# A change to a kernel

A Trainium2 kernel in Tile. Each change is traced through the code before it is run; then its result is given, and at the end why.

## The reference

~~~python
import math
import jax, jax.numpy as jnp
from jax import lax
import numpy as np
D_MODEL = 1024
BATCH = 1
SEQ = 512
DEPTH = 2
FOX_HEADS = 8
FOX_HEAD_DIM = 64
DIFF_HEADS = 4
DIFF_HEAD_DIM = 64
DIFF_V_DIM = 2 * DIFF_HEAD_DIM
FOX_WIDTH = FOX_HEADS * FOX_HEAD_DIM
DIFF_WIDTH = DIFF_HEADS * DIFF_V_DIM
MIX_WIDTH = FOX_WIDTH + DIFF_WIDTH
D_FF = 2816
Q_BLOCK = 128
ROPE_THETA = 10000.0
NORM_EPS = 1e-5
FFN_RES_WEIGHT = 0.5
IN_SPLITS = [FOX_WIDTH, FOX_WIDTH, FOX_WIDTH, FOX_HEADS,
             2 * DIFF_HEADS * DIFF_HEAD_DIM, 2 * DIFF_HEADS * DIFF_HEAD_DIM, DIFF_WIDTH]
IN_COLS = int(sum(IN_SPLITS))
IN_OFFSETS = [int(v) for v in np.cumsum(IN_SPLITS)[:-1]]
kernel_name = "hymba_fox_diffattn_macaron"
def _rmsnorm(x, gain):
    x32 = x.astype(jnp.float32)
    y = x32 * lax.rsqrt(jnp.mean(x32 * x32, axis=-1, keepdims=True) + NORM_EPS)
    return (y * gain.astype(jnp.float32)).astype(x.dtype)
def _swiglu(h, w_gate_up, w_down):
    g, u = jnp.split(h @ w_gate_up, 2, axis=-1)
    return (jax.nn.silu(g) * u) @ w_down
def _rope_tables(seq, dim):
    inv_freq = 1.0 / (ROPE_THETA ** (jnp.arange(0, dim, 2, dtype=jnp.float32) / dim))
    pos = jnp.arange(seq, dtype=jnp.float32)
    freqs = pos[:, None] * inv_freq[None, :]
    emb = jnp.concatenate([freqs, freqs], axis=-1)
    return jnp.cos(emb), jnp.sin(emb)
def _apply_rope(t, cos, sin):
    t32 = t.astype(jnp.float32)
    t1, t2 = jnp.split(t32, 2, axis=-1)
    rot = jnp.concatenate([-t2, t1], axis=-1)
    return (t32 * cos + rot * sin).astype(t.dtype)
def _causal_block_attention(q_f, k_f, v_f, cum_f, q_d, k_d, v_d, lam):
    B, Hf, S, Df = q_f.shape
    Hd, Dh = q_d.shape[1], q_d.shape[-1]
    Dv = v_d.shape[-1]
    nb = S // Q_BLOCK
    qf_blk = jnp.moveaxis(q_f.reshape(B, Hf, nb, Q_BLOCK, Df), 2, 0)
    cf_blk = jnp.moveaxis(cum_f.reshape(B, Hf, nb, Q_BLOCK), 2, 0)
    qd_blk = jnp.moveaxis(q_d.reshape(B, Hd, 2, nb, Q_BLOCK, Dh), 3, 0)
    k_pos = jnp.arange(S)
    scale_f = Df ** -0.5
    scale_d = Dh ** -0.5
    def one_block(args):
        qf, cf, qd, blk = args
        q_pos = blk * Q_BLOCK + jnp.arange(Q_BLOCK)
        causal = k_pos[None, :] <= q_pos[:, None]
        s_f = jnp.einsum('bhqd,bhkd->bhqk', qf, k_f).astype(jnp.float32) * scale_f
        s_f = s_f + cf[..., :, None] - cum_f[..., None, :]
        s_f = jnp.where(causal, s_f, -jnp.inf)
        p_f = jax.nn.softmax(s_f, axis=-1)
        o_f = jnp.einsum('bhqk,bhkd->bhqd', p_f.astype(v_f.dtype), v_f)
        s_d = jnp.einsum('bhcqd,bhckd->bhcqk', qd, k_d).astype(jnp.float32) * scale_d
        s_d = jnp.where(causal, s_d, -jnp.inf)
        p_d = jax.nn.softmax(s_d, axis=-1)
        a_d = p_d[:, :, 0] - lam * p_d[:, :, 1]
        o_d = jnp.einsum('bhqk,bhkd->bhqd', a_d.astype(v_d.dtype), v_d)
        return o_f, o_d
    o_f, o_d = lax.map(one_block, (qf_blk, cf_blk, qd_blk, jnp.arange(nb)))
    o_f = jnp.moveaxis(o_f, 0, 2).reshape(B, Hf, S, Df)
    o_d = jnp.moveaxis(o_d, 0, 2).reshape(B, Hd, S, Dv)
    return o_f, o_d
def _hybrid_mixer(h, w_in, forget_bias, lq1, lk1, lq2, lk2, subln, w_out, lambda_init):
    B, S, _ = h.shape
    proj = h @ w_in
    fq, fk, fv, ff, dq, dk, dv = jnp.split(proj, IN_OFFSETS, axis=-1)
    to_heads_f = lambda t: t.reshape(B, S, FOX_HEADS, FOX_HEAD_DIM).transpose(0, 2, 1, 3)
    q_f, k_f, v_f = to_heads_f(fq), to_heads_f(fk), to_heads_f(fv)
    log_f = jax.nn.log_sigmoid((ff + forget_bias).astype(jnp.float32))
    cum_f = jnp.cumsum(log_f.transpose(0, 2, 1), axis=-1)
    to_heads_d = lambda t: t.reshape(B, S, DIFF_HEADS, 2, DIFF_HEAD_DIM).transpose(0, 2, 3, 1, 4)
    cos, sin = _rope_tables(S, DIFF_HEAD_DIM)
    q_d = _apply_rope(to_heads_d(dq), cos, sin)
    k_d = _apply_rope(to_heads_d(dk), cos, sin)
    v_d = dv.reshape(B, S, DIFF_HEADS, DIFF_V_DIM).transpose(0, 2, 1, 3)
    lam = (jnp.exp(jnp.sum(lq1.astype(jnp.float32) * lk1.astype(jnp.float32)))
           - jnp.exp(jnp.sum(lq2.astype(jnp.float32) * lk2.astype(jnp.float32)))
           + lambda_init)
    o_f, o_d = _causal_block_attention(q_f, k_f, v_f, cum_f, q_d, k_d, v_d, lam)
    o_d = _rmsnorm(o_d, subln) * (1.0 - lambda_init)
    o_f = o_f.transpose(0, 2, 1, 3).reshape(B, S, FOX_WIDTH)
    o_d = o_d.transpose(0, 2, 1, 3).reshape(B, S, DIFF_WIDTH)
    return jnp.concatenate([o_f, o_d], axis=-1) @ w_out
def setup_inputs(seed: int = 0) -> dict:
    key = jax.random.key(seed)
    ks = jax.random.split(key, 20)
    nrm = lambda k, shape, fan_in: jax.random.normal(k, shape, jnp.float32) * fan_in ** -0.5
    gain = lambda k, shape: 1.0 + 0.02 * jax.random.normal(k, shape, jnp.float32)
    return {
        "x": jax.random.normal(ks[0], (BATCH, SEQ, D_MODEL), jnp.float32),
        "ffn1_norm": gain(ks[1], (DEPTH, D_MODEL)),
        "ffn1_w_gate_up": nrm(ks[2], (DEPTH, D_MODEL, 2 * D_FF), D_MODEL),
        "ffn1_w_down": nrm(ks[3], (DEPTH, D_FF, D_MODEL), D_FF),
        "mix_norm": gain(ks[4], (DEPTH, D_MODEL)),
        "w_in": nrm(ks[5], (DEPTH, D_MODEL, IN_COLS), D_MODEL),
        "forget_bias": jax.random.uniform(ks[6], (DEPTH, FOX_HEADS), jnp.float32, 1.0, 4.0),
        "lambda_q1": 0.1 * jax.random.normal(ks[7], (DEPTH, DIFF_HEAD_DIM), jnp.float32),
        "lambda_k1": 0.1 * jax.random.normal(ks[8], (DEPTH, DIFF_HEAD_DIM), jnp.float32),
        "lambda_q2": 0.1 * jax.random.normal(ks[9], (DEPTH, DIFF_HEAD_DIM), jnp.float32),
        "lambda_k2": 0.1 * jax.random.normal(ks[10], (DEPTH, DIFF_HEAD_DIM), jnp.float32),
        "diff_subln": gain(ks[11], (DEPTH, DIFF_V_DIM)),
        "w_out": nrm(ks[12], (DEPTH, MIX_WIDTH, D_MODEL), MIX_WIDTH),
        "ffn2_norm": gain(ks[13], (DEPTH, D_MODEL)),
        "ffn2_w_gate_up": nrm(ks[14], (DEPTH, D_MODEL, 2 * D_FF), D_MODEL),
        "ffn2_w_down": nrm(ks[15], (DEPTH, D_FF, D_MODEL), D_FF),
        "final_norm": gain(ks[16], (D_MODEL,)),
    }
def reference(x, ffn1_norm, ffn1_w_gate_up, ffn1_w_down, mix_norm, w_in, forget_bias,
              lambda_q1, lambda_k1, lambda_q2, lambda_k2, diff_subln, w_out,
              ffn2_norm, ffn2_w_gate_up, ffn2_w_down, final_norm):
    for layer in range(DEPTH):
        lambda_init = 0.8 - 0.6 * math.exp(-0.3 * layer)
        x = x + FFN_RES_WEIGHT * _swiglu(_rmsnorm(x, ffn1_norm[layer]),
                                         ffn1_w_gate_up[layer], ffn1_w_down[layer])
        x = x + _hybrid_mixer(_rmsnorm(x, mix_norm[layer]), w_in[layer], forget_bias[layer],
                              lambda_q1[layer], lambda_k1[layer], lambda_q2[layer],
                              lambda_k2[layer], diff_subln[layer], w_out[layer], lambda_init)
        x = x + FFN_RES_WEIGHT * _swiglu(_rmsnorm(x, ffn2_norm[layer]),
                                         ffn2_w_gate_up[layer], ffn2_w_down[layer])
    return _rmsnorm(x, final_norm)
_drawn_inputs = setup_inputs
def setup_inputs(seed=0):
    import zlib
    import numpy as np
    out = dict(_drawn_inputs(seed))
    spreads = {}
    factors = {'ffn1_norm': 4.097,
     'lambda_q2': 4.713,
     'diff_subln': 16.326,
     'ffn2_norm': 5.817,
     'final_norm': 8.139,
     'mix_norm': 2.762}
    for name, (base, spread) in spreads.items():
        noise = np.random.default_rng([zlib.crc32(name.encode()), seed]).standard_normal(out[name].shape)
        drawn = base * np.exp(spread * noise) if base else spread * noise
        out[name] = __import__('jax').numpy.asarray(drawn.astype(out[name].dtype))
    for name, factor in factors.items():
        out[name] = (out[name] * factor).astype(out[name].dtype)
    return out
~~~

## The kernel

This version passes the check below. Parts that the changes do not touch are left out, as marked.

~~~python
import math
from contextlib import ExitStack
import concourse.bass as bass
import concourse.tile as tile
from concourse import mybir
from concourse._compat import with_exitstack
F32 = mybir.dt.float32
F32R = mybir.dt.float32r
BF16 = mybir.dt.bfloat16
AF = mybir.ActivationFunctionType
ALU = mybir.AluOpType
AX = mybir.AxisListType
P = 128
S = 512
D = 1024
KT = D // P
KP = KT // 2
FF = 2816
DEPTH = 2
FOX_H = 8
# ... lines 21 to 27 stand in the diff
TARGET = [128, 238, 290, 344, 393, 490, 497, 522, 525, 552, 560, 590, 604, 616]
CHUNKS = (512, 512, 256, 512, 512, 512)
COL0 = [sum(CHUNKS[:i]) for i in range(len(CHUNKS))]
BLOCKS = ("11", "12", "21", "22")
B11, B21, B22, T1, T2, T3, T4 = range(7)
# ... lines 33 to 39 stand in the diff
def trunk(ctx, tc, xT, x, gains, gain_row, w_gu, w_dn, w_in, w_ff, w_out, fbias, lams, subln, consts, rope, out):
    nc = tc.nc
    act, dve, pool, pe, sp = nc.scalar, nc.vector, nc.gpsimd, nc.tensor, nc.sync
    const = ctx.enter_context(tc.tile_pool(name="const", bufs=1))
    sb = ctx.enter_context(tc.tile_pool(name="sb", bufs=1))
    sm = ctx.enter_context(tc.tile_pool(name="sm", bufs=4))
    ps = ctx.enter_context(tc.tile_pool(name="ps", bufs=1, space=bass.MemoryType.PSUM))
    dram = ctx.enter_context(tc.tile_pool(name="dram", bufs=2, space=bass.MemoryType.DRAM))
    turn = {}
    def nxt(key, n):
        i = turn.get(key, 0)
        turn[key] = i + 1
        return i % n
    def psum(tag, name=None):
        return ps.tile([P, S], F32, tag=tag, name=name or f"ps_{tag}", bufs=3 if tag == "a" else 5)
    def home(tag, shape, dt, name):
# ... lines 56 to 145 stand in the diff
        PARTS += [("u", c), ("d", c - 1)]
    PARTS.append(("d", NCH - 1))
    def part_order(kind, c):
        if kind == "u":
            return FIRST if c == 0 else STEADY
        return FINAL if c == NCH - 1 else STEADY
    xt_ = [None] * KP
    len_x = list(range(KP)) * DEPTH
    OUT_K = (4, 5, 6, 7, 0, 1, 2)
    for n in range(2 * DEPTH):
        l = n // 2
        if n % 2 == 1:
            for i in range(24 + len(OUT_K)):
                k = OUT_K[i - 24] if i >= 24 else None
                tag = MIX[i % 3] if i < 24 else None if k >= 4 else MIX[(i - 28) % 3]
                stream.append(plain(w_in[l, i] if i < 24 else w_out[l, k], f"R{(i + 1) % 3}", tag))
# ... lines 162 to 182 stand in the diff
        tag, w = ready.pop(0)
        now[0] = None if keep else tag
        return w
    gains_sb = const.tile([P, 7, KT], F32, name="gains_sb")
    ngains = const.tile([P, 7, KT], F32, name="ngains")
# ... lines 188 to 191 left out
    act.dma_start(out=gains_sb, in_=gains)
    act.activation(out=zero, in_=zero, func=AF.Silu)
    warm_ps = psum("b")
# ... lines 195 to 200 left out
    ones = const.tile([P, P], F32R, name="ones")
# ... lines 202 to 205 left out
    xs = [const.tile([P, D], F32, name=f"x{t}") for t in range(NB)]
    def first_consts():
        sp.dma_start(out=ident, in_=consts[:, 0:P])
        stage = home("s2", [P, 1024], F32, "stage")
        sp.dma_start(out=stage[:, 0:3 * P], in_=consts[:, P:4 * P])
# ... lines 211 to 214 left out
        pool.memset(eps_t, EPS)
        sp.dma_start(out=subln_sb, in_=subln)
        sp.dma_start(out=fb_sb, in_=fbias.partition_broadcast(P))
        for j in range(2):
            pool.memset(rf(pt3[j][:, 0:P]), 0.0)
    def refine(y, v, t):
        dve.tensor_tensor(out=t, in0=v, in1=y, op=ALU.mult)
        dve.tensor_tensor(out=t, in0=t, in1=y, op=ALU.mult)
        dve.tensor_scalar(out=t, in0=t, scalar1=-0.5, scalar2=1.5, op0=ALU.mult, op1=ALU.add)
# ... lines 224 to 254 stand in the diff
            o = e * S + half * 256
            hi, lo = xt_[kp][:, o:o + 256], xt_[kp][:, 2 * S + o:2 * S + o + 256]
            act.activation(out=hi, in_=src[:, e], func=AF.Copy, scale=g)
            dve.scalar_tensor_tensor(out=lo, in0=src[:, e], scalar=g, in1=rf(hi), op0=ALU.mult, op1=ALU.subtract)
    bt = {}
    def form_tiles(i, name):
        return home(f"XA{i}", [P, 2, 4, 256], F32R, name), home(f"XB{i}", [P, 2, 3, 256], F32R, name)
    def form(xf, f, ts):
        t, i = (xf[0], f) if f < 4 else (xf[1], f - 4)
        return t[:, 0, i, ts], t[:, 1, i, ts]
    def form_split(t, ws, i0, i1):
        split(ws, t[:, 0, i0:i1], t[:, 1, i0:i1])
    def prep_forms(n, half, kp, src=None):
        src = turn_x(half, kp) if src is None else src
        g = [gains_sb[:, n, 2 * kp + e:2 * kp + e + 1] for e in range(2)]
        ng = ngains[:, n, 2 * kp:2 * kp + 1]
        if half == 0:
            b = bt[kp] = t_tile([P, 2, 256], F32, "bt", kp)
            for e in range(2):
                act.activation(out=b[:, e], in_=src[:, e], func=AF.Copy, scale=g[e])
            xt_[kp] = form_tiles(kp, f"xf{kp}")
            form_split(xt_[kp][0], b, 0, 2)
            return
        b = bt.pop(kp)
        w = home(f"w{kp % 2}", [P, 5, 256], F32, "ws")
        act.activation(out=w[:, 0], in_=src[:, 1], func=AF.Copy, scale=g[1])
        dve.scalar_tensor_tensor(out=w[:, 1], in0=src[:, 0], scalar=ng, in1=b[:, 0], op0=ALU.mult, op1=ALU.add)
        dve.scalar_tensor_tensor(out=w[:, 3], in0=src[:, 0], scalar=ng, in1=w[:, 0], op0=ALU.mult, op1=ALU.add)
        rest(w, b[:, 1])
        form_split(xt_[kp][0], w[:, 0:2], 2, 4)
        form_split(xt_[kp][1], w[:, 2:5], 0, 3)
    def rest(w, b21):
        dve.scalar_tensor_tensor(out=w[:, 2], in0=w[:, 1], scalar=-1.0, in1=w[:, 0], op0=ALU.mult, op1=ALU.subtract)
        dve.scalar_tensor_tensor(out=w[:, 4], in0=w[:, 2], scalar=-1.0, in1=b21, op0=ALU.mult, op1=ALU.subtract)
    def mm3(p, lhs, rhs, start, stop, again=False):
        (lh, ll), (rh, rl) = lhs, rhs
# ... lines 291 to 315 stand in the diff
        r = (4 + 4 * c) % 6
        spots = {nm: [(r + 2 * i + p) % 6 for p in range(2)] for i, nm in enumerate(("p1", "p5", "u2"))}
        tl = {nm: [None, None] for nm in spots}
        hs = [[None, None], [None, None]]
        pa = banks("b", "ps_c")
        def keep(nm, p, src):
            t = tl[nm][p] = t_tile([P, S], F32, nm, spots[nm][p])
            act.copy(out=t[:, 0:cols], in_=src[:, 0:cols])
        def done(q, p):
            rc, nr = norm["rc"], norm["nr"]
            t1, t2 = p, 2 + p
            cs = slice(0, cols)
# ... lines 328 to 335 left out
            elif q == "2":
                dve.tensor_tensor(out=w("p1"), in0=own["b"][p][:, cs], in1=w("p1"), op=ALU.add)
                act.activation(out=w("p1"), in_=w("p1"), func=AF.Silu, scale=rc[:, t1:t1 + 1])
            elif q == "7":
                dve.tensor_tensor(out=w("p5"), in0=pa[p][:, cs], in1=w("p5"), op=ALU.add)
            elif q == "3":
                dve.tensor_tensor(out=w("u2"), in0=own["c"][p][:, cs], in1=w("u2"), op=ALU.add)
                norm["mark"] = act.activation(out=w("u2"), in_=w("u2"), func=AF.Silu, scale=rc[:, t2:t2 + 1])
            if q == "4":
                dve.scalar_tensor_tensor(out=w("p1"), in0=pa[p][:, cs], scalar=nr[:, t1:t1 + 1], in1=w("p1"),
                                         op0=ALU.mult, op1=ALU.mult)
                hs[0][p] = w("p1")
            if q == ("3" if order.index("3") > order.index("7") else "7"):
# ... lines 349 to 369 stand in the diff
        for kp in range(CHUNKS[c] // 256):
            def one(kp=kp):
                pj = [psum("ab"[j], "ps_t") for j in range(2)]
                for j in range(2):
                    for e in range(2):
                        for p in range(2):
                            o = (2 * kp + e) * P
                            pe.transpose(pj[j][:, e * 256 + p * P:e * 256 + (p + 1) * P], hs[j][p][:, o:o + P], ident)
                s1, s2 = [p.rearrange("p (e s) -> p e s", e=2) for p in pj]
                b = home(f"b{kp}", [P, 2, 256], F32, "hb")
                act.copy(out=b, in_=s1)
                w = home(f"w{kp}", [P, 5, 256], F32, "ws")
                act.copy(out=w[:, 0], in_=s2[:, 1])
                dve.tensor_tensor(out=w[:, 1], in0=b[:, 0], in1=s2[:, 0], op=ALU.subtract)
                dve.tensor_tensor(out=w[:, 3], in0=w[:, 0], in1=s2[:, 0], op=ALU.subtract)
                rest(w, b[:, 1])
                if where[kp][0] == "X":
                    f = form_tiles(where[kp][1], "hf")
                    parts = [(f[1], w[:, 2:5], 0, 3), (f[0], w[:, 0:2], 2, 4)]
                else:
                    t = home(where[kp], [P, 2, 7, 256], F32R, "hf")
                    f = t, t[:, :, 4:7]
                    parts = [(t, w, 2, 7)]
                yf.append(f)
                form_split(f[0], b, 0, 2)
                for p in parts:
                    form_split(*p)
            out_.append(one)
        return out_
    def down(c, order, after, yf, x_done):
        pa, own = banks("b", "ps_c"), {}
        kps = CHUNKS[c] // 256
        def upd(t, half, src, scale):
            xc = xs[t][:, half * S:(half + 1) * S]
            dve.scalar_tensor_tensor(out=xc, in0=src, scalar=scale, in1=xc, op0=ALU.mult, op1=ALU.add)
        def done(q, p):
# ... lines 406 to 408 left out
            elif q == "5":
                upd(t2, 1, own["c"][p], -0.5)
            elif q == "6":
                upd(t2, 0, pa[p], 0.5)
            elif q == "2":
                upd(t1, 0, own["b"][p], 0.5)
            elif q == "7":
                upd(t2, 1, pa[p], -0.5)
            elif q == "3":
# ... lines 418 to 452 stand in the diff
        tri_f = home("V1", [P, S], F32, "tri_f")
        side.update(rope=rt, lt=lt, tri_f=tri_f)
        with tc.issue_after(norm["mark"].ins):
            act.dma_start(out=rt, in_=rope)
# ... lines 457 to 464 stand in the diff
            xg.append((xk[:, o:o + S], xk[:, 2 * S + o:3 * S + o]))
        rope_t = [side["rope"][:, i] for i in range(2)]
        lt, tri_f = side["lt"], side["tri_f"]
        wf = lt[:, 6].rearrange("p (k h) -> p k h", h=FOX_H)
        tri = home("V2", [P, S], F32R, "tri")
        pg = [home(f"G{3 + i}", [P, 2048], F32, f"pg{i}") for i in range(2)]
# ... lines 471 to 474 left out
        def pm_tile():
            return pg[nxt("pm", 2)][:, 1280:1792]
# ... lines 477 to 517 left out
        def v_mm():
            pv = [psum(c) for c in V_BANKS]
            for b in range(4):
                wh, wl = next_w(2)
                for kk in range(2):
                    k = 2 * b + kk
                    sl = slice(kk * S, (kk + 1) * S)
                    xh, xl = xg[k]
                    for t in range(NB):
                        ts = slice(t * P, (t + 1) * P)
# ... lines 528 to 557 left out
        def gates():
# ... lines 559 to 573 left out
            m, a, e, r, s2, sr, sn = [zt[:, i] for i in range(7)]
# ... lines 575 to 603 left out
        def split_q(t):
            qkt = [home(f"XB{nxt('qk', KP)}", [P, 3, S], F32R, "qk") for _ in range(2)]
            q1 = [t[:, 2] for t in qkt]
            for m in range(2):
                own = slice(64 * m, 64 * m + 64)
# ... lines 609 to 641 left out
        def proj(name, first=False):
            res, wait = [], []
            for c in range(2):
                wh, wl = next_w(2 if name != ("f", 3) else 1 - c)
                p = psum("a")
                for k in range(KT):
                    sl = slice(k * P, (k + 1) * P)
                    mm3(p, (wh[:, sl], wl[:, sl]), xg[k], k == 0, k == KT - 1)
                    if wait and k == 3:
                        finish_norm()
                        evict(*wait.pop())
                    yield 3
                if first and c == 0:
                    nrm["dg"] = diag()
                    wait.append((name, c, p, res))
                else:
                    evict(name, c, p, res)
            qk[name] = res
        units = [("d", h) for h in range(DIFF_H)] + [("f", h) for h in range(FOX_H)]
# ... lines 661 to 672 left out
        def softmax_step(u, qb):
            kind, h = units[u]
            n = (qb + 1) * P
            st = sm.tile([P, 6], F32, tag="st", name="st", bufs=6)
            if kind == "d":
                q1, kk = qk[("d", h)]
                pm = []
                for m in range(2):
# ... lines 681 to 684 left out
                    act.activation(out=e[:, 0:n], in_=e[:, 0:n], func=AF.Exp, scale=-1.0, bias=st[:, m:m + 1],
                                   accum_out=st[:, 2 + m:3 + m])
# ... lines 687 to 693 left out
            else:
# ... lines 695 to 700 left out
                dve.tensor_tensor_reduce(out=e, in0=p[:, 0:n], in1=cbs[h][:, 0:n], op0=ALU.add, op1=ALU.min,
                                         scale=1.0, scalar=3.0e38, accum_out=st[:, 0:1])
# ... lines 703 to 733 left out
        def pv_step(u, kb):
# ... lines 735 to 738 left out
            th, tl, cols = pts.pop((u, kb))
            hs = slice(h * P, (h + 1) * P)
# ... lines 741 to 752 left out
            if kind == "d":
                o = os_[h // 2][:, h % 2]
                act.copy(out=o, in_=po)
                sq = t_tile([P, S], F32, "osq")
# ... lines 757 to 770 left out
            else:
                if h % 2 == 0:
                    fo["u"] = pm_tile()
                own = slice(64 * (h % 2), 64 * (h % 2) + 64)
# ... lines 775 to 781 left out
        def diff_norm():
# ... lines 783 to 793 left out
            def one(h):
# ... lines 795 to 807 left out
        def out_mm(p, g, half, k, first, last):
            (t, c), (wh, wl) = g, wo[k]
            ts = slice((2 * half + t) * P, (2 * half + t + 1) * P)
            oh, ol = ovt[k]
            sl = slice(c * S, (c + 1) * S)
            mm3(p, (oh[:, ts], ol[:, ts]), (wh[:, sl], wl[:, sl]), first, last)
        def out_add(p, g, half):
            t, c = g
            xc = xs[2 * half + t][:, c * S:(c + 1) * S]
            dve.tensor_tensor(out=xc, in0=p, in1=xc, op=ALU.add)
        po1 = {}
        def out_early():
            for i, k in enumerate(early):
                take_wo(k)
                for g in GROUPS[:3]:
                    if i == 0:
                        po1[g] = psum("a")
# ... lines 825 to 827 left out
            po1[g] = psum("b")
            for i, k in enumerate(early):
                out_mm(po1[g], g, 0, k, i == 0, False)
                yield 3
            take_wo(2)
            for g in GROUPS:
# ... lines 834 to 839 stand in the diff
            wo[3] = split(got, w3[:, 0], w3[:, 1])
            ensure(1)
# ... lines 842 to 845 left out
            po2 = {g: psum("a" if i < 3 else "b") for i, g in enumerate(GR2)}
# ... lines 847 to 849 left out
            for kp in range(KP):
# ... lines 851 to 860 left out
        def run(g):
            for _ in g:
                pass
        early = [4, 5, 6, 7, 0, 1]
        def filler():
# ... lines 866 to 873 left out
            for p_, n in ((proj(("d", 3)), 3), (proj(("f", 0)), 3)):
                for _ in range(n):
                    yield next(p_)
                next(gt)
                yield from p_
            yield from fox_v()
# ... lines 880 to 886 stand in the diff
            while done[0] < n:
                w = next(fill, None)
                if w is None:
                    return
                done[0] += w
        fill_to(LEAD)
        target = [LEAD] + TARGET
        for s in range(4 * len(units) + 5 + LAG):
# ... lines 895 to 910 left out
            if 0 <= v < len(units):
                pv_step(v, kb)
            pace(3)
        while later:
            later.pop(0)()
        run(fill)
# ... lines 917 to 1042 stand in the diff
    c[i, i] = 1.0
    c[:, P:2 * P] = np.where(i[None, :] <= i[:, None], 0.0, 1e30)
    c[:, 2 * P:2 * P + S] = (np.arange(S)[None, :] >= i[:, None]).astype(np.float32)
# ... lines 1046 to 1050 left out
def kernel(**inp):
# ... lines 1052 to 1106 left out
    aps = [nc.dram_tensor(n, v.shape, mybir.dt.from_np(v.dtype), kind="ExternalInput").ap()
           for n, v in arrays.items()]
    aps.append(nc.dram_tensor("out", (S, D), F32, kind="ExternalOutput").ap())
# ... lines 1110 to 1114 left out
~~~

## The check

Each version is built for the chip and then run in the instruction-level simulator with its race detector on. The run must end, and the outputs must be finite and agree with the reference within bounds. A version can fail by a data race, a semaphore race, a deadlock, NaN or inf, wrong values, a read of memory that it has not written, or a refusal by the build. The simulator fills memory that was never written with NaN and refuses most reads of bytes that still belong to an earlier tile. Tile gives a tile its slot at its first write; tiles of one tag take their slots in the order in which the code first writes them, while other ready work may be reordered; a deadlock over slots is found when the kernel is built. The race detector takes semaphore waits and drains, with what follows from them, as order. Queue order serves between TensorE's matmuls and transposes, except in the row-tile case below; on another engine it does not order a compute instruction's write after an earlier compute instruction's read, whatever the distance. It also counts as data races, when nothing orders them, two engines on one PSUM bank and 32-partition quadrant, reads included; two matmuls from different row tiles of one tiling mode into one bank and quadrant; and two Pool instructions in which different Q7 cores both read or both write the same 16 partitions, the cores being counted from each operand's start partition. A wait on an engine's compute instruction covers its earlier compute instructions. Most reads of SBUF or PSUM bytes last written under another tensor's name are refused, padding included.

## Change 1, to the kernel above

~~~diff
--- before.py
+++ after.py
@@ -21,7 +21,7 @@
 DIFF_H = 4
 NB = S // P
 EPS = 1e-5
-WARM = 10
+WARM = 18
 V_BANKS = "aaab"
 LAG = 1
 LEAD = 70
@@ -33,7 +33,7 @@
 XFORM = {"1": B11, "2": B21, "3": B22, "4": T4, "5": T1, "6": T2, "7": T3}
 STEADY = "1562734"
 FIRST = "1256374"
-FINAL = "1267453"
+FINAL = "1265734"
 def rf(t):
     return t.bitcast(F32)
 @with_exitstack
@@ -56,90 +56,105 @@
         return sb.tile(shape, dt, tag=tag, name=name, bufs=1)
     def t_tile(shape, dt, name, i=None):
         return home(f"t{nxt('t', 6) if i is None else i}", shape, dt, name)
+    step = [1024]
     def split(src, hi, lo):
         act.copy(out=hi, in_=src)
         dve.tensor_tensor(out=lo, in0=src, in1=rf(hi), op=ALU.subtract)
+        return hi, lo
+    def split_w(src, hi, lo):
+        w = min(step[0], src.shape[-1])
+        for o in range(0, src.shape[-1], w):
+            split(src[:, o:o + w], hi[:, o:o + w], lo[:, o:o + w])
         return hi, lo
     def ring_tile(tag, cols):
         g = home(tag, [P, 2, 1024], F32R, "wg")
         return g[:, 0, :cols], g[:, 1, :cols]
     def raw_tile(tag, cols, src):
         t = home(tag, [P, 1024], F32, "raw")
-        sp.dma_start(out=t[:, :cols], in_=src)
+        w = min(step[0], cols)
+        for o in range(0, cols, w):
+            sp.dma_start(out=t[:, o:o + w], in_=src[:, o:o + w])
         return t[:, :cols]
     RING = ("G4", "G3", "G2", "G0", "G1")
     MIX = ("G1", "G2", "G0")
     stream = []
-    def forms(order, groups, cols, where, down, ring0):
-        raw, sums = {}, {}
-        def blk(b, h):
-            if (b, h) not in raw:
-                tag, src = where(b, h)
-                raw[b, h] = raw_tile(tag, cols, src)
-            return raw[b, h]
-        def add(out_, a, b):
-            dve.tensor_tensor(out=out_, in0=a, in1=b, op=ALU.add)
-            return out_
-        def five(h):
-            if ("5", h) not in sums:
-                s = home("s0" if down else f"s{h}", [P, 1024], F32, "fs")[:, :cols]
-                sums["5", h] = add(s, blk("21", h), blk("22", h))
-            return sums["5", h]
-        def six(h):
-            if ("6", h) not in sums:
-                s5 = five(h)
-                s = home("s1", [P, 1024], F32, "fs")[:, :cols] if down else s5
-                sums["6", h] = add(s, s5, blk("11", h))
-            return sums["6", h]
-        def source(f, h):
-            if f == "5":
-                return five(h)
+    busy = set()
+    def forms(order, groups, cols, where, ring0):
+        raw = {}
+        keys = [(f, h) for f in order for h in range(groups)]
+        if order == FIRST:
+            keys[:2 * groups] = [(f, h) for h in range(groups) for f in order[:2]]
+        seen = set()
+        last = {"11": ("2", "6"), "12": ("3",), "22": ("4",), "5": ("5", "6"), "7": ("7",)}
+        def get(b, h, must=True):
+            if (b, h) in raw:
+                return raw[b, h]
+            tag = where(b, h)[0]
+            if tag in busy:
+                assert not must, (tag, b, h)
+                return None
+            busy.add(tag)
+            if b in "57":
+                one, two = {"5": ("21", "22"), "7": ("11", "21")}[b]
+                t = raw_tile(tag, cols, where(one, h)[1])
+                pool.dma_start(out=t, in_=where(two, h)[1], accum_op=ALU.add)
+            else:
+                t = raw_tile(tag, cols, where(b, h)[1])
+            raw[b, h] = t
+            return t
+        uses = {"1": "11", "2": "12", "5": "5", "6": "5", "3": "12", "7": "7", "4": "22"}
+        def make(f, h, tag):
+            src = get(uses[f], h)
             if f == "6":
-                return six(h)
-            if f == "3":
-                s = six(h)
-                return add(s, s, blk("12", h))
-            if f == "7":
-                six(h)
-                return add(blk("11", h), blk("11", h), blk("21", h))
-            return blk({"1": "11", "2": "12", "4": "22"}[f], h)
-        uses = {"1": ("11",), "2": ("12",), "5": ("21", "22"), "6": ("11", "21", "22"), "3": ("12",), "7": ("11", "21"),
-                "4": ("22",)}
+                src = get("11", h)
+                dve.tensor_tensor(out=src, in0=get("5", h), in1=src, op=ALU.add)
+            w = split_w(src, *ring_tile(tag, cols))
+            seen.add((f, h))
+            if f in "26" and ("2", h) in seen and ("6", h) in seen:
+                dve.tensor_tensor(out=raw["12", h], in0=raw["12", h], in1=raw["11", h], op=ALU.add)
+            for b, fs in last.items():
+                if f in fs and all((g, h) in seen for g in fs):
+                    busy.discard(where(b, h)[0])
+            return w
         i = ring0
-        for f in order:
-            for h in range(groups):
-                tag = RING[i % 5]
-                i += 1
-                stream.append((tag, lambda f=f, h=h: [blk(b, h) for b in uses[f]],
-                               lambda f=f, h=h, tag=tag: split(source(f, h), *ring_tile(tag, cols))))
+        for f, h in keys:
+            tag = RING[i % 5]
+            i += 1
+            stream.append((tag, 9 if f in "57" else 6, lambda f=f, h=h: get(uses[f], h, False),
+                           lambda f=f, h=h, tag=tag: make(f, h, tag)))
         return i
     def gu_units(n, c, order, i):
         groups = 2 if CHUNKS[c] == 512 else 1
         base = sum(8 if w == 512 else 4 for w in CHUNKS[:c])
-        tags = {("11", 0): "R0", ("11", 1): "R1", ("21", 0): "R2", ("22", 0): "V0", ("21", 1): "V1",
-                ("22", 1): "V2", ("12", 0): "V3", ("12", 1): "V4"}
-        return forms(order, groups, 1024,
-                     lambda b, h: (tags[b, h], w_gu[n, base + BLOCKS.index(b) * groups + h]), False, i)
+        tags = {("11", 0): "R0", ("11", 1): "R1", ("7", 0): "R2", ("22", 0): "V0", ("7", 1): "V1",
+                ("22", 1): "V2", ("12", 0): "V3", ("12", 1): "V4", ("5", 0): "s0", ("5", 1): "s1"}
+        return forms(order, groups, 1024, lambda b, h: (
+            tags.get((b, h)), w_gu[n, base + BLOCKS.index(b) * groups + h] if b in BLOCKS else None), i)
     def dn_units(n, c, order, i):
         cols = CHUNKS[c] // 256 * 512
         base = sum(CHUNKS[:c]) // 256 * 4 * 512
-        tags = {"11": "R0", "21": "R1", "22": "R2", "12": "V0"}
+        tags = {"11": "s2", "7": "R2", "22": "V0", "12": "V3", "5": "s0"}
         def where(b, h):
-            o = base + BLOCKS.index(b) * cols
-            return tags[b], w_dn[n, o * P:(o + cols) * P].rearrange("(p s) -> p s", p=P)
-        return forms(order, 1, cols, where, True, i)
+            src = None
+            if b in BLOCKS:
+                o = base + BLOCKS.index(b) * cols
+                src = w_dn[n, o * P:(o + cols) * P].rearrange("(p s) -> p s", p=P)
+            return tags.get(b), src
+        return forms(order, 1, cols, where, i)
     def plain(src, raw_tag, tag):
         got = []
         def need():
-            if not got:
+            if not got and raw_tag not in busy:
+                busy.add(raw_tag)
                 got.append(raw_tile(raw_tag, 1024, src))
         def make():
             need()
+            busy.discard(raw_tag)
             if tag is None:
                 w = xt_[len_x.pop(0)]
                 return split(got[0], w[:, 0:1024], w[:, 1024:2048])
             return split(got[0], *ring_tile(tag, 1024))
-        return tag, need, make
+        return tag, 3, need, make
     NCH = len(CHUNKS)
     PARTS = [("u", 0)]
     for c in range(1, NCH):
@@ -162,21 +177,22 @@
         r = 0
         for kind, c in PARTS:
             r = (gu_units if kind == "u" else dn_units)(n, c, part_order(kind, c), r)
-    ready = []
+    ready, running = [], []
     pos = [0]
     live = set()
     now = [None]
     def ensure(n):
         while len(ready) < n and pos[0] < len(stream):
-            tag, _, make = stream[pos[0]]
+            tag, _, _, make = stream[pos[0]]
             if tag in live:
                 return
             pos[0] += 1
             if tag is not None:
                 live.add(tag)
             ready.append((tag, make()))
-            for _, need, _ in stream[pos[0]:pos[0] + 2]:
-                need()
+            for i, (_, early, need, _) in enumerate(stream[pos[0]:pos[0] + 9]):
+                if i < early and running:
+                    need()
     def next_w(ahead=4, keep=False):
         live.discard(now[0])
         ensure(1 + ahead)
@@ -224,31 +240,34 @@
         dve.tensor_tensor(out=y, in0=y, in1=t, op=ALU.mult)
     norm = {}
     def squares(half):
-        if half == 0:
+        if "ss" not in norm:
             norm["ss"] = sm.tile([P, NB], F32, tag="ss", name="ss", bufs=2)
         for t in (2 * half, 2 * half + 1):
             sq = home("s2", [P, 1024], F32, "sq")
             act.activation(out=sq, in_=xs[t], func=AF.Square, accum_out=norm["ss"][:, t:t + 1])
-    def rms():
+    def rms(ss=None):
         st = sm.tile([P, 4, NB], F32, tag="nst", name="nst", bufs=2)
         v, t, rc, nr = [st[:, i] for i in range(4)]
-        dve.tensor_scalar(out=v, in0=norm["ss"], scalar1=1.0 / D, scalar2=EPS, op0=ALU.mult, op1=ALU.add)
+        dve.tensor_scalar(out=v, in0=norm.pop("ss") if ss is None else ss, scalar1=1.0 / D, scalar2=EPS,
+                          op0=ALU.mult, op1=ALU.add)
         act.activation(out=rc, in_=v, func=AF.Sqrt)
         dve.reciprocal(out=rc, in_=rc)
         refine(rc, v, t)
         dve.tensor_scalar(out=nr, in0=rc, scalar1=-1.0, scalar2=None, op0=ALU.mult)
         norm["rc"], norm["nr"] = rc, nr
-    def turn_x(half, kp):
-        p = psum("ab"[nxt("turn", 2)], "ps_t")
+    def turn_x(half, kp, tag=None):
+        p = psum(tag or "ab"[nxt("turn", 2)], "ps_t")
         for e in range(2):
             for j in range(2):
                 k = 2 * kp + e
                 pe.transpose(p[:, e * 256 + j * P:e * 256 + (j + 1) * P],
                              xs[2 * half + j][:, k * P:(k + 1) * P], ident)
         return p.rearrange("p (e s) -> p e s", e=2)
+    opened = set()
     def prep_plain(n, half, kp, src=None):
         src = turn_x(half, kp) if src is None else src
-        if half == 0:
+        if kp not in opened:
+            opened.add(kp)
             xt_[kp] = home(f"XA{kp}", [P, 4 * S], F32R, f"XA{kp}")
         for e in range(2):
             g = gains_sb[:, n, 2 * kp + e:2 * kp + e + 1]
@@ -291,25 +310,23 @@
         pe.matmul(p, lh, rh, start=start, stop=False, skip_group_check=again)
         pe.matmul(p, lh, rl, start=False, stop=False, skip_group_check=again)
         pe.matmul(p, ll, rh, start=False, stop=stop, skip_group_check=again)
-    def product(q, units, per, cols, xf, pp, p_done, unit_done):
+    def product(q, h, per, cols, xf, pp, p_done):
         f = XFORM[q]
         start, again = q in "125", q in "6743"
         kps = len(xf)
-        for h in range(units):
-            wh, wl = next_w()
-            for p in range(2):
-                ts = slice(p * P, (p + 1) * P)
-                for i in range(per):
-                    kp = h * per + i
-                    sl = slice(i * cols, (i + 1) * cols)
-                    mm3(pp[p][:, 0:cols], form(xf[kp], f, ts), (wh[:, sl], wl[:, sl]),
-                        start and kp == 0, kp == kps - 1, again)
-                if h == units - 1:
-                    p_done(q, p)
-            unit_done()
+        wh, wl = next_w()
+        for p in range(2):
+            ts = slice(p * P, (p + 1) * P)
+            for i in range(per):
+                kp = h * per + i
+                sl = slice(i * cols, (i + 1) * cols)
+                mm3(pp[p][:, 0:cols], form(xf[kp], f, ts), (wh[:, sl], wl[:, sl]),
+                    start and kp == 0, kp == kps - 1, again)
+            if (h + 1) * per == kps:
+                p_done(q, p)
     def banks(tag, name):
         return [psum(tag, name) for p in range(2)]
-    def gate_up(c, order, after, xf):
+    def gate_up(c, order, after):
         cols = CHUNKS[c]
         units = 2 if cols == 512 else 1
         own = {}
@@ -349,21 +366,20 @@
                 dve.scalar_tensor_tensor(out=w("p5"), in0=w("p5"), scalar=nr[:, t2:t2 + 1], in1=w("u2"),
                                          op0=ALU.mult, op1=ALU.mult)
                 hs[1][p] = w("p5")
-        def behind():
-            if after:
-                after.pop(0)()
-        for q in order:
+        keys = [(q, h) for q in order for h in range(units)]
+        if order == FIRST:
+            keys[:2 * units] = [(q, h) for h in range(units) for q in order[:2]]
+        for i, (q, h) in enumerate(keys):
             if q == "2":
-                own["b"] = pp = banks("b", "ps_2")
+                pp = own["b"] = own.get("b") or banks("b", "ps_2")
             elif q in "53":
-                if own.get("c") is None:
-                    own["c"] = banks("a", "ps_5")
-                pp = own["c"]
+                pp = own["c"] = own.get("c") or banks("a", "ps_5")
             else:
                 pp = pa
-            product(q, units, KP // units, cols, xf, pp, done, behind)
-        while after:
-            behind()
+            product(q, h, KP // units, cols, list(xt_), pp, done)
+            for f in after.pop(i, ()):
+                f()
+        assert not after
         return hs
     def turn_h(c, hs, where, yf):
         out_ = []
@@ -418,35 +434,32 @@
                 upd(t2, 0, own["c"][p], 0.5)
             else:
                 upd(t1, 1, pa[p], -0.5)
-        def behind():
-            if after:
-                after.pop(0)()
-        for q in order:
+        for i, q in enumerate(order):
             if q == "2":
-                own["b"] = pp = banks("b", "ps_2")
+                pp = own["b"] = banks("b", "ps_2")
             elif q in "53":
-                if own.get("c") is None:
-                    own["c"] = banks("a", "ps_5")
-                pp = own["c"]
+                pp = own["c"] = own.get("c") or banks("a", "ps_5")
             else:
                 pp = pa
-            product(q, 1, kps, S, yf, pp, done, behind)
+            product(q, 0, kps, S, yf, pp, done)
+            for f in after.pop(i, ()):
+                f()
             x_done(q)
-        while after:
-            behind()
     def ffn(pieces, x_done):
         hs, yf = {}, {}
         def turned(c):
             yf[c] = []
-            return turn_h(c, hs.pop(c), (("X", 2), ("X", 3)) if c == NCH - 1 else ("y0", "y1"), yf[c])
+            fs = turn_h(c, hs.pop(c), (("X", 2), ("X", 3)) if c == NCH - 1 else ("y0", "y1"), yf[c])
+            return {1 + i: [f] for i, f in enumerate(fs)}
         for kind, c in PARTS:
             order = part_order(kind, c)
             if kind == "u":
-                hs[c] = gate_up(c, order, pieces if c == 0 else turned(c - 1), list(xt_))
+                hs[c] = gate_up(c, order, pieces if c == 0 else turned(c - 1))
             else:
-                after = turned(NCH - 1) if c == NCH - 2 else []
+                after = turned(NCH - 1) if c == NCH - 2 else {}
                 down(c, order, after, yf.pop(c), x_done if c == NCH - 1 else lambda q: None)
     side = {}
+    LENT = ("s0", "s1", "s2", "V0", "V1", "V2", "V3", "V4")
     def mixer_loads(l):
         rt = home("V4", [P, 2, S], F32, "rope")
         lt = t_tile([P, 7, 64], F32, "lt")
@@ -457,8 +470,9 @@
             act.dma_start(out=lt[:, 0:4], in_=lams[l:l + 1].partition_broadcast(P))
             act.dma_start(out=lt[:, 6], in_=w_ff[l])
             act.dma_start(out=tri_f, in_=consts[:, 2 * P:2 * P + S])
-    def mixer(l, n_next):
+    def mixer(l, n_next, mid):
         lam_init = 0.8 - 0.6 * math.exp(-0.3 * l)
+        busy.update(LENT)
         xg = []
         for k in range(KT):
             xk, o = xt_[k // 2], (k % 2) * S
@@ -834,6 +848,7 @@
                 out_mm(po1[g], g, 0, 2, False, False)
                 yield 3
         def out_rest():
+            busy.difference_update(LENT)
             got = home("R2", [P, 1024], F32, "raw")
             sp.dma_start(out=got, in_=w_out[l, 3])
             w3 = home("G3", [P, 2, 1024], F32R, "wg")
@@ -880,7 +895,11 @@
             for j in range(1, 4):
                 yield from proj(("f", j))
             yield from out_early()
-        run(proj(("d", 0), first=True))
+        head = proj(("d", 0), first=True)
+        for _ in range(KT // 2):
+            next(head)
+        mid()
+        run(head)
         fill = filler()
         done = [0]
         def fill_to(n):
@@ -917,126 +936,140 @@
         out_rest()
     last_ = {}
     def tail(q):
+        gr, st = last_.get("gr"), last_.get("st")
+        def cols(c):
+            return slice(c * S, (c + 1) * S)
         def sq(t, c):
-            j = home("s2", [P, S], F32, "sq")
-            act.activation(out=j, in_=xs[t][:, c * S:(c + 1) * S], func=AF.Square, accum_out=last_["st", t][:, c:c + 1])
-        def gained(t, c):
-            pool.tensor_tensor(out=xs[t][:, c * S:(c + 1) * S], in0=xs[t][:, c * S:(c + 1) * S],
-                               in1=last_["gr"][:, c * S:(c + 1) * S], op=ALU.mult)
-        def finish(t):
-            st = last_["st", t]
-            v, r, w = st[:, 2:3], st[:, 3:4], st[:, 4:5]
-            dve.tensor_tensor(out=w, in0=st[:, 0:1], in1=st[:, 1:2], op=ALU.add)
+            j = t_tile([P, S], F32, "sq")
+            act.activation(out=j, in_=xs[t][:, cols(c)], func=AF.Square, accum_out=st[:, c, t:t + 1])
+        def finish(t0, early):
+            ts = slice(t0, t0 + 2)
+            w, r, v = st[:, 2, ts], st[:, 3, ts], st[:, 4, ts]
+            dve.tensor_tensor(out=w, in0=st[:, 0, ts], in1=st[:, 1, ts], op=ALU.add)
             act.activation(out=r, in_=w, func=AF.Sqrt, scale=1.0 / D, bias=last_["eps"])
             dve.tensor_scalar(out=v, in0=w, scalar1=1.0 / D, scalar2=EPS, op0=ALU.mult, op1=ALU.add)
             dve.reciprocal(out=r, in_=r)
-            dve.scalar_tensor_tensor(out=w, in0=v, scalar=r, in1=r, op0=ALU.mult, op1=ALU.mult)
+            dve.tensor_tensor(out=w, in0=v, in1=r, op=ALU.mult)
+            dve.tensor_tensor(out=w, in0=w, in1=r, op=ALU.mult)
             dve.tensor_scalar(out=w, in0=w, scalar1=-0.5, scalar2=1.5, op0=ALU.mult, op1=ALU.add)
             dve.tensor_tensor(out=r, in0=r, in1=w, op=ALU.mult)
-            for c in range(2):
-                xc = xs[t][:, c * S:(c + 1) * S]
-                if c == 1:
-                    act.activation(out=xc, in_=xc, func=AF.Copy, scale=r)
-                else:
-                    dve.scalar_tensor_tensor(out=xc, in0=xc, scalar=r, in1=last_["gr"][:, 0:S],
-                                             op0=ALU.mult, op1=ALU.mult)
-                sp.dma_start(out=out[t * P:(t + 1) * P, c * S:(c + 1) * S], in_=xc)
+            for t in (t0, t0 + 1):
+                for c in (1, 0):
+                    xc = xs[t][:, cols(c)]
+                    if c == early:
+                        act.activation(out=xc, in_=xc, func=AF.Copy, scale=r[:, t - t0:t - t0 + 1])
+                    else:
+                        dve.scalar_tensor_tensor(out=xc, in0=xc, scalar=r[:, t - t0:t - t0 + 1], in1=gr[:, cols(c)],
+                                                 op0=ALU.mult, op1=ALU.mult)
+                    sp.dma_start(out=out[t * P:(t + 1) * P, cols(c)], in_=xc)
+        def early_half(t, c):
+            sq(t, c)
+            pool.tensor_tensor(out=xs[t][:, cols(c)], in0=xs[t][:, cols(c)], in1=gr[:, cols(c)], op=ALU.mult)
         if q == "1":
             gr = last_["gr"] = home("XA0", [P, D], F32, "gr")
             sp.dma_start(out=gr, in_=gain_row.partition_broadcast(P))
+            last_["st"] = sm.tile([P, 5, NB], F32, tag="fst", name="fst", bufs=1)
             with tc.issue_after(norm["mark"].ins):
                 act.activation(out=zero, in_=zero, func=AF.Sqrt)
             eps_z = last_["eps"] = sm.tile([P, 1], F32, tag="nlam", name="eps_z", bufs=1)
             dve.tensor_scalar(out=eps_z, in0=zero, scalar1=EPS, scalar2=None, op0=ALU.add)
-            for t_ in range(NB):
-                last_["st", t_] = sm.tile([P, 6], F32, tag="st", name="st", bufs=6)
+        elif q == "6":
+            for t in (0, 1):
+                early_half(t, 0)
+        elif q == "7":
+            for t in (2, 3):
+                early_half(t, 1)
+        elif q == "3":
+            for t in (2, 3):
+                sq(t, 0)
+            finish(2, 1)
         elif q == "4":
-            for t_ in range(2):
-                for c in (0, 1):
-                    sq(t_, c)
-                gained(t_, 1)
-            for t_ in range(2):
-                finish(t_)
-        elif q == "5":
-            for t_ in (2, 3):
-                sq(t_, 1)
-                gained(t_, 1)
+            for t in (0, 1):
+                sq(t, 1)
+            finish(0, 0)
+    held = []
+    def to_next(prep, first, q):
+        if q == "1":
+            opened.clear()
+            first()
+        elif q == "6":
+            for kp in (0, 1):
+                prep(0, kp, None)
         elif q == "3":
-            for t_ in (2, 3):
-                sq(t_, 0)
-                finish(t_)
-    def to_forms(n):
-        def f(q):
-            if q == "6":
-                for kp in range(2):
-                    prep_forms(n, 0, kp)
-        return f
-    def to_plain(n, l):
-        def f(q):
-            if q == "1":
-                mixer_loads(l)
-            elif q == "6":
-                for kp in range(2):
-                    prep_plain(n, 0, kp)
-            elif q == "5":
-                held[:] = [turn_x(0, kp) for kp in (2, 3)]
-                squares(0)
-        return f
-    held = []
-    def ahead(n):
+            held[:] = [turn_x(1, 2, "a"), turn_x(1, 3, "b")]
+        elif q == "4":
+            for kp in (0, 1):
+                prep(1, kp, turn_x(1, kp, "b"))
+    def rest_of(prep):
+        s1 = [turn_x(0, kp, "a") for kp in (2, 3)]
         for kp in (2, 3):
-            prep_forms(n, 0, kp)
+            prep(0, kp, s1[kp - 2])
+    def second_rest(prep):
+        for kp in (2, 3):
+            prep(1, kp, held.pop(0))
+    def sums():
         squares(0)
-    def second(n):
-        def a(kps, last):
-            for kp in kps:
-                prep_forms(n, 1, kp)
-            if last:
-                squares(1)
-                rms()
-        return [lambda: a((0, 1), False), lambda: a((2, 3), True)]
+        squares(1)
+        rms()
     xf = home("y0", [P, KP, 2, S], F32, "xin")
     def load_xt(half, kp):
         hs = slice(half * 256, half * 256 + 256)
         sp.dma_start(out=xf[:, kp, :, hs], in_=xT[:, kp, :, hs])
+    pool.tensor_scalar(out=ngains, in0=gains_sb, scalar1=-1.0, scalar2=None, op0=ALU.mult)
     load_xt(0, 0)
+    step[0] = 512
+    ensure(1)
     load_xt(0, 1)
-    ensure(1)
+    ensure(2)
+    step[0] = 1024
+    for kp in (0, 1):
+        prep_forms(0, 0, kp, xf[:, kp, :, 0:256])
     load_xt(0, 2)
     load_xt(0, 3)
-    pool.tensor_scalar(out=ngains, in0=gains_sb, scalar1=-1.0, scalar2=None, op0=ALU.mult)
-    ensure(2)
+    ensure(4)
+    for kp in (2, 3):
+        prep_forms(0, 0, kp, xf[:, kp, :, 0:256])
     for kp in range(KP):
         load_xt(1, kp)
-    ensure(4)
-    for t_ in range(NB):
-        sp.dma_start(out=xs[t_], in_=x[t_ * P:(t_ + 1) * P, :])
     first_consts()
-    for kp in range(KP):
-        prep_forms(0, 0, kp, xf[:, kp, :, 0:256])
-    def first_second():
-        for kp in range(KP):
+    running.append(True)
+    def first_forms(kps):
+        for kp in kps:
             prep_forms(0, 1, kp, xf[:, kp, :, 256:512])
-        squares(0)
-        squares(1)
-        rms()
-    pieces = [first_second]
+    def first_rms():
+        acc = t_tile([P, S], F32, "acc", 5)
+        for k in range(KT):
+            src = xf[:, k // 2, k % 2, :]
+            sq = acc if k == 0 else home(f"b{k % 2}", [P, S], F32, "sq")
+            act.activation(out=sq, in_=src, func=AF.Square)
+            if k:
+                dve.tensor_tensor(out=acc, in0=acc, in1=sq, op=ALU.add)
+        p = psum("a")
+        for b in range(NB):
+            pe.matmul(p[:, b:b + 1], acc[:, b * P:(b + 1) * P], rf(ones[:, 0:1]), start=True, stop=True)
+        rms(p[:, 0:NB])
+    def load_x():
+        for t in range(NB):
+            sp.dma_start(out=xs[t], in_=x[t * P:(t + 1) * P, :])
+    pieces = {0: [lambda: first_forms((0, 1))], 1: [lambda: first_forms((2, 3)), first_rms], 6: [load_x]}
     for l in range(DEPTH):
         n = 3 * l + 1
-        ffn(pieces, to_plain(n, l))
-        for kp in (2, 3):
-            prep_plain(n, 0, kp, held.pop(0))
-        for kp in range(KP):
-            prep_plain(n, 1, kp)
-        squares(1)
-        rms()
-        mixer(l, n + 1)
+        plain_ = lambda half, kp, src, n=n: prep_plain(n, half, kp, src)
+        forms_ = lambda half, kp, src, n=n: prep_forms(n + 1, half, kp, src)
+        nforms_ = lambda half, kp, src, n=n: prep_forms(n + 2, half, kp, src)
+        ffn(pieces, lambda q, l=l: to_next(plain_, lambda: mixer_loads(l), q))
+        second_rest(plain_)
+        def mid():
+            rest_of(plain_)
+            sums()
+        mixer(l, n + 1, mid)
+        pieces = {0: [lambda: [forms_(1, kp, None) for kp in (0, 1)]],
+                  1: [lambda: [forms_(1, kp, None) for kp in (2, 3)], lambda: squares(1), rms]}
         if l < DEPTH - 1:
-            ffn(second(n + 1), to_forms(n + 2))
-            ahead(n + 2)
-            pieces = second(n + 2)
+            ffn(pieces, lambda q: to_next(nforms_, lambda: None, q))
+            pieces = {0: [lambda: rest_of(nforms_)], 1: [lambda: second_rest(nforms_), sums]}
         else:
-            ffn(second(n + 1), tail)
+            ffn(pieces, tail)
 def _consts(np):
     c = np.zeros((P, P + 640), np.float32)
     i = np.arange(P)
~~~

### Trace

1. Hunks in diff order.
- `WARM` 10→18; `FINAL` "1267453"→"1265734".
- `split_w` and `raw_tile` cut by `step[0]`. `forms` is rewritten: the sums "5" and "7" come from an accumulating Pool DMA, and `busy` guards raw tags (R0-R2, V0-V4, s0-s2). `gu_units`, `dn_units` and `plain` follow.
- `ensure` looks 9 units ahead, once `running` is set.
- `squares`, `rms(ss)`, `turn_x(tag)`, and `prep_plain` with `opened`.
- `product` does one unit; `gate_up`, `down` and `ffn` take `after` as a dict by key index.
- Mixer: `LENT`, `mid`, and a split head.
- `tail` is regrouped; `to_next`, `rest_of`, `second_rest` and `sums` are new; `first_rms` uses matmul; the layer loop builds `pieces` from lambdas.

2. Accumulation under the new `FINAL`. "1265734" gives pa the sequence 1, 6, 7, 4 and own["c"] the sequence 5, 3. The old order gives the same two. The starts "125" still come first in their banks. The order closes.

3. Weight sums. "5" is 21+22 and "7" is 11+21, the second addend by `accum_op=ALU.add` on Pool. The Trainium skill's DMA page makes accumulate a GpSimd-issued feature and requires waiting for the earlier DMA to the same bytes; both DMAs write one tile, so Tile orders them. "6" does `src = 5 + 11` into the 11 tile. "12" then gains 11 once 2 and 6 are both in `seen`, so "3" is 12+6, as before. In `FIRST`, `STEADY` and `FINAL`, 1 precedes 6, and 3 follows 2 and 6. The values agree.

4. Could `get` assert, or `plain` hit an empty `got`? Equal `early` values are scanned in stream order, so the earlier unit claims first. The differing ones are "5" (s0, s1) and "7" (R2) at 9. Of the others, only the plain units want R2, at 3. In u0 the keys are 1,2,1,2,5,5,6,6,3,3,7,..., so "7" is index 10, outside the 9-unit window until two u0 units are made. For plains 26 to 30 with tags R0,R1,R2,R0,R1: after 26 is made, 29 claims R0 before u0's (1,0) at i=4; after 27, 30 claims R1; after 29, u0 claims R0. No collision appears. `take_wo` is left out, so its lookahead stays unseen.

5. PSUM slots ("a" 3, "b" 5). In the last down, `to_next` at "3" holds one a and one b. a: c's 2 + 1 = 3. At "4" b: pa 2 + held 1, plus a turn. Into the next gate_up: after key 0, `rest_of` takes two a beside the held one, 3. Key 1 has b: held 1 + pa 2 + own b 2 = 5. `second_rest` then frees the held pair, before own c asks for a. The counts fit.

6. t-slots, chunk 2 (one unit, keys 1,5,6). r=0 puts p5 in t2,t3, which chunk 1's p1 occupies (r=2). `turned(1)` now runs after keys 1 and 2, so a new tile on t2 can be written in code before the old one's transposes. The new write has to await the old tile's release. Do the transposes wait for that write? They need pj in a (2 of 3 taken by c) and in b, and hs tiles already finished. Nothing leads back, so no cycle is seen; the body of `done` for 1, 5 and 6 is left out.

7. First norm. acc sums x² of the eight K slices, fp32. Four matmuls with `start=True` write columns 0..3 of one bank. Per the Trainium skill's PSUM page, `first_mm` clears bits and not data, and nothing accumulates here, so p[:, 0:4] holds all four sums. `rms` reads one PSUM operand on VectorE, which is legal. It runs after key 1; the first reader of rc is done("2") at key 3. Closed.

8. Which xs halves are finished when read? (t1,0) after 2; (t2,1) after 5 and 7; (t2,0) after 6 and 3; (t1,1) after 4. `to_next` reads (t1,0) at "6", (t2,1) at "3", (t2,0) at "4"; `rest_of` reads (t1,1) afterwards. `tail` squares each half after its last update and multiplies the early half by gr exactly once. Both agree. (The line for q "1" is left out.)

9. Mixer head. `second_rest(plain_)` opens xt_[2] and xt_[3] before xg is built. Four `next` calls cover k=0..3, all from xt_[0] and xt_[1]; then `mid` writes half 0 of kp 2,3 before k=4. `mid` is called in the iteration that defines plain_, so its gain is n=1 or 4, as intended.

10. The layer loop by hand. l=0: n=1; `nforms_ = lambda half, kp, src, n=n: prep_forms(n + 2, ...)` binds row 3. `ffn(pieces, lambda q: to_next(nforms_, lambda: None, q))` runs at once, so kp 0,1 (at "6" and "4") use row 3, ffn1_norm of layer 1. Then `pieces = {0: [lambda: rest_of(nforms_)], 1: [lambda: second_rest(nforms_), sums]}` only stores lambdas.

l=1: n=4. Before any ffn call, `nforms_` is assigned again, now with n=4. It is a local of `trunk`, and the stored lambdas look the name up when called. They are called inside `ffn(pieces, lambda q, l=l: to_next(plain_, ...))` of l=1, after the reassignment. Is the old function kept by a default argument? `n=n` protects n inside each nforms_, but the stored lambdas have no default for `nforms_`. So they call `prep_forms(6, 0, kp, ...)` and `prep_forms(6, 1, kp, ...)` for kp 2,3.

11. Effect. `gains_sb` is [P, 7, KT], so row 6 is in bounds and filled by the DMA from `gains`. Rows 1..5 serve the mixer and FFN norms in sequence, row 6 being the slot past them; the host packing is left out. Features 512..1023 of layer 1's first FFN input are scaled by row 6 rather than row 3. If row 6 is the final gain, the factors 8.139 and 4.097 make that half about twice too large. Both halves of the tokens and `ngains` use row 6, so the numbers stay finite. The removed `pieces = second(n + 2)` passed the index as a function argument; no such capture remains.

12. Other lambdas: the `forms_` pieces of mixer→FFN are used in their own iteration, and `lambda l=l: mixer_loads(l)` is consumed at once. Only the cross-layer pieces are hit.

13. Weighing. The late-bound gain row is met on every schedule, raises nothing at build, and changes layer 1's SwiGLU input over half the channels; the final norm does not undo it. The slot order of step 6 and the lookahead of step 4 remain weaker risks. The forecast is finite but wrong output.

Verdict before the run: it gives wrong values (chance of passing: 4 in 100).

### Result

The version gave wrong values.

~~~text
output 0 (1, 512, 1024): relative error 6.358e-01 (under 2e-2 is asked for); farthest at (0, 502, 495): -5.109047889709473 for 21.881277084350586
~~~

## Trying a fix

Steps 10 and 11 found this fault: the stored `rest_of` and `second_rest` lambdas look up `nforms_` late, which fits the finite relative error 6.358e-01 against 2e-2. Binding it when `pieces` is built keeps the regrouping; the `forms_` and `plain_` closures run in their own iteration.

~~~diff
--- before.py
+++ after.py
@@ -1068,5 +1068,5 @@
         if l < DEPTH - 1:
             ffn(pieces, lambda q: to_next(nforms_, lambda: None, q))
-            pieces = {0: [lambda: rest_of(nforms_)], 1: [lambda: second_rest(nforms_), sums]}
+            pieces = {0: [lambda prep=nforms_: rest_of(prep)], 1: [lambda prep=nforms_: second_rest(prep), sums]}
         else:
             ffn(pieces, tail)
~~~

Both stored calls now carry the function of l=0, so kp 2 and 3 take gain row 3 in both token halves, as kp 0 and 1 already do. `f()` passes no argument, so the default stands. Instructions, tiles and their order are unchanged, and only the gain offset moves, so slots and waits should hold as before. The remaining risk is a second numeric fault hidden behind the large error, for which the printed lines give no sign. Chance of passing: 93 in 100.

The patched version passed the check.

The pass confirms that early binding restores agreement with the reference in the simulator; the patched version was not run on a chip. The patch cures the fault and adds no order: both stored calls keep their place and only the function they receive changes. It gives up no part of the change. No other stored piece printed needs the same mend. The hunks share one run, so none is proven alone.

## Why change 1 failed

The rule is Python's: a free name in a stored function is looked up when the function is called, and a default inside the function that the name denotes does not fix the name. Before the change, `ahead(n + 2)` ran at once and `second(n + 2)` took the index as an argument. By the code, the wrong row is fixed in the emitted instructions, so a chip would also compute wrong values (not run).

The trace in hindsight. The trace's forecast was right. Step 10 decided it, by asking whether `n=n` protects the stored name; step 11 followed the row to features 512..1023, and 8.139/4.097 is indeed about 2.

Step 4 is false in its list `"7" (R2)`: in `gu_units`, `tags` gives ("7", 0) R2 but ("7", 1) V1. Its conclusion survives. Step 12 misquotes a lambda: the code has `lambda q, l=l: to_next(plain_, lambda: mixer_loads(l), q)`, with the default on the outer one. Its point holds, since that lambda is used in its own iteration.

Step 11's size estimate rests on the left-out packing; its "If" says so. Steps 4, 6 and 8 name the left-out `take_wo`, `done` and q "1" lines.

The doubts on lookahead (step 4) and t-slots (step 6) concern lines that stand in the patched version too; its pass settles them for the build and simulator.

To carry over. When the Python code that builds a kernel stores a function and calls it later, check every free name in it for rebinding before the call; a default inside the inner function does not bind the name that holds it.
